# A change to a kernel

A Trainium2 kernel in Tile for eight cores. Each change is traced through the code before it is run; then its result is given, and at the end why.

## The inputs

From the reference program:

~~~python
D_MODEL = 2048
BATCH = 1
SEQ = 256
DEPTH = 1
CHUNK = 64
NORM_EPS = 1e-6
GDN_HEADS = 8
GDN_HEAD_DIM = 128
GDN_WIDTH = GDN_HEADS * GDN_HEAD_DIM
GDN_CONV = 4
ATT_HEADS = 8
ATT_HEAD_DIM = 128
ATT_WIDTH = ATT_HEADS * ATT_HEAD_DIM
ATT_LEFT_CHUNKS = 8
BAND = (ATT_LEFT_CHUNKS + 1) * CHUNK
REL_MAX = 256
REL_SIZE = REL_MAX + CHUNK
D_FF = 5504
IN_SPLIT = (GDN_WIDTH, GDN_WIDTH, GDN_WIDTH, GDN_WIDTH, GDN_HEADS, GDN_HEADS,
            ATT_WIDTH, ATT_WIDTH, ATT_WIDTH, D_MODEL, D_MODEL)
IN_WIDTH = sum(IN_SPLIT)
kernel_name = "hybrid_gdn_chunkattn_macaron_block"
_drawn_inputs = setup_float32
def setup_float32(seed: int = 0) -> dict:
    key = jax.random.key(0)
    ks = jax.random.split(key, 24)
    f32 = jnp.float32
    L = DEPTH
    nrm = lambda k, shape, fan_in: jax.random.normal(k, shape, f32) * (fan_in ** -0.5)
    gain = lambda k, shape: 1.0 + 0.02 * jax.random.normal(k, shape, f32)
    dt = jnp.exp(jax.random.uniform(ks[8], (L, GDN_HEADS), f32, math.log(1e-3), math.log(1e-1)))
    return {
        "x": jax.random.normal(ks[0], (BATCH, SEQ, D_MODEL), f32),
        "ffn1_norm": gain(ks[1], (L, D_MODEL)),
        "ffn1_w_gate": nrm(ks[2], (L, D_MODEL, D_FF), D_MODEL),
        "ffn1_w_up": nrm(ks[3], (L, D_MODEL, D_FF), D_MODEL),
        "ffn1_w_down": nrm(ks[4], (L, D_FF, D_MODEL), D_FF),
        "mix_norm": gain(ks[5], (L, D_MODEL)),
        "w_in": nrm(ks[6], (L, D_MODEL, IN_WIDTH), D_MODEL),
        "gdn_conv": nrm(ks[7], (L, GDN_CONV, 3 * GDN_WIDTH), GDN_CONV),
        "gdn_A_log": jnp.log(jax.random.uniform(ks[9], (L, GDN_HEADS), f32, 1.0, 16.0)),
        "gdn_dt_bias": dt + jnp.log(-jnp.expm1(-dt)),
        "gdn_out_norm": gain(ks[10], (L, GDN_HEAD_DIM)),
        "att_q_norm": gain(ks[11], (L, ATT_HEAD_DIM)),
        "att_k_norm": gain(ks[12], (L, ATT_HEAD_DIM)),
        "att_rel_bias": 0.1 * jax.random.normal(ks[13], (L, ATT_HEADS, REL_SIZE), f32),
        "w_branch_gdn": nrm(ks[14], (L, GDN_WIDTH, D_MODEL), GDN_WIDTH),
        "w_branch_att": nrm(ks[15], (L, ATT_WIDTH, D_MODEL), ATT_WIDTH),
        "w_out": nrm(ks[16], (L, D_MODEL, D_MODEL), D_MODEL),
        "ffn2_norm": gain(ks[17], (L, D_MODEL)),
        "ffn2_w_gate": nrm(ks[18], (L, D_MODEL, D_FF), D_MODEL),
        "ffn2_w_up": nrm(ks[19], (L, D_MODEL, D_FF), D_MODEL),
        "ffn2_w_down": nrm(ks[20], (L, D_FF, D_MODEL), D_FF),
    }
def setup_float32(seed=0):
    import zlib
    import numpy as np
    out = dict(_drawn_inputs(seed))
    spreads = {}
    factors = {'ffn1_norm': 5.903,
     'mix_norm': 5.132,
     'gdn_out_norm': 8.0,
     'att_q_norm': 8.0,
     'att_k_norm': 8.0,
     'att_rel_bias': 29.238,
     'ffn2_norm': 22.304}
    for name, (base, spread) in spreads.items():
        noise = np.random.default_rng([zlib.crc32(name.encode()), seed]).standard_normal(out[name].shape)
        drawn = base * np.exp(spread * noise) if base else spread * noise
        out[name] = __import__('jax').numpy.asarray(drawn.astype(out[name].dtype))
    for name, factor in factors.items():
        out[name] = (out[name] * factor).astype(out[name].dtype)
    return out
def setup_inputs():
    return {k: jnp.asarray(v).astype(jnp.bfloat16) for k, v in setup_float32(0).items()}
~~~

## The kernel

This version passes the check below. Parts that the changes do not touch are left out, as marked.

~~~python
import numpy as np
import concourse.bass as bass
from concourse import mybir
F32 = mybir.dt.float32
BF = mybir.dt.bfloat16
H16 = mybir.dt.float16
ACT = mybir.ActivationFunctionType
OP = mybir.AluOpType
AX = mybir.AxisListType
ALL = ("core_a", "core_b", "hbm")
T = 256
EPS = 1e-6
NF = 5
TAIL = 48
def input_shard_spec():
    col = (None, None, ALL)
    return {
        "ffn1_w_gate": col, "ffn1_w_up": col, "ffn1_w_down": col,
        "ffn2_w_gate": col, "ffn2_w_up": col, "ffn2_w_down": col,
        "w_branch_gdn": col, "w_branch_att": col, "w_out": col,
        "mix_norm": (None, ALL), "ffn2_norm": (None, ALL),
        "gdn_A_log": (None, ALL), "gdn_dt_bias": (None, ALL),
        "att_rel_bias": (None, ALL, None),
    }
def _tables():
    sel = np.zeros((8, 128, 2), np.float32)
    for p in range(8):
        for r in range(8):
            sel[p, r * 16 + p, 0] = 1
            sel[p, r * 16 + 8 + p, 1] = 1
    return sel
def kernel(tc, ins, outs):
    nc = tc.nc
    PE, DVE, SC, GP, SP = nc.tensor, nc.vector, nc.scalar, nc.gpsimd, nc.sync
    G = [list(range(8))]
    out = outs[0]
    tsel = _tables()
    sel_d = nc.inline_tensor(tsel.reshape(8 * 128, 2), name="sel_tab")
    pid = SP.partition_id()
    import contextlib
    with contextlib.ExitStack() as es:
        sb = es.enter_context(tc.sbuf_pool(name="sb", bufs=1))
        ps = es.enter_context(tc.psum_pool(name="ps", bufs=1))
        def S(shape, dt, name, tag=None, bufs=None):
            kw = {}
            if tag:
                kw["tag"] = tag
            if bufs:
                kw["bufs"] = bufs
            return sb.tile(shape, dt, name=name, **kw)
        cnt = [0]
        def acc():
            cnt[0] += 1
            return ps.tile([128, 2, T], F32, name=f"acc{cnt[0]}", tag="acc", bufs=4)
        def misc(shape=(128, 512), dt=F32):
            cnt[0] += 1
            return ps.tile(list(shape), dt, name=f"misc{cnt[0]}", tag="misc", bufs=3)
        def att(shape=(128, 512), dt=F32):
            cnt[0] += 1
            return ps.tile(list(shape), dt, name=f"att{cnt[0]}", tag="att", bufs=1)
        C = {"order": False}
        def pe(i):
            if C["order"]:
                dep(i, C.get("pe"), False)
                C["pe"] = i
            return i
        def mm(o, l, r, start, stop):
            return pe(PE.matmul(o, l, r, start=start, stop=stop))
        def mma(o, l, r, start, stop):
            return pe(PE.matmul(o, l, r, start=start, stop=stop, skip_group_check=True))
        def tr(o, i, ident):
            return pe(PE.transpose(o, i, ident))
        def dep(ins, on, sync=True):
            if on is not None:
                tc.add_manual_dep(ins.ins, on.ins.name, mybir.DependencyInfo(
                    mybir.DependencyClass.Sync if sync else mybir.DependencyClass.NoSync,
                    mybir.DependencyReason.DATA), reason="order")
        flight = []
        def load(dst, src, kb, on=None, window=2048, **kw):
            i = SP.dma_start(out=dst, in_=src, **kw)
            dep(i, on)
            tot = kb
            for j_, k_ in reversed(flight):
                if tot + k_ > window:
                    dep(i, j_)
                    break
                tot += k_
            flight.append((i, kb))
            return i
        xtt = S([128, 2, 2048], BF, "xt", tag="xa")
        xt = [xtt[:, t] for t in range(2)]
        n1r = S([16, 128], BF, "n1r")
        nrow = S([7, 128], BF, "nrow")
        def load_x(q):
            SP.dma_start(out=xtt[:, :, q * 512:(q + 1) * 512],
                         in_=ins["x"][0, :, q * 512:(q + 1) * 512].rearrange("(t p) c -> p t c", p=128))
        load_x(0)
        SP.dma_start(out=n1r[:], in_=ins["ffn1_norm"][0, :].rearrange("(k p) -> k p", p=128))
        MC = [(0, 384), (384, 304)]
        def load_gu(pre, i, nm, on=None, split=4, window=2048):
            o, n = MC[i]
            w = S([128, 16, n], BF, f"{pre}{nm}{i}", tag=f"w{nm}{i}")
            k = 16 // split
            parts = []
            for q in range(split):
                parts.append(lambda on=on, q=q: load(w[:, q * k:(q + 1) * k, :], ins[f"{pre}_w_{nm}"][0, q * k * 128:(q + 1) * k * 128, o:o + n]
                                              .rearrange("(k p) c -> p k c", p=128), 4 * n // split, on, window))
            return w, parts
        def issue(parts):
            for f in parts:
                f()
        def load_d(pre, p, on=None, window=2048):
            v = ins[f"{pre}_w_down"][0].rearrange("(r f) c -> f r c", r=8)
            n = 128 if p < NF else TAIL
            w = S([n, 8, 256], BF, f"{pre}dn{p}", tag=f"wdn{p}")
            load(w[:], v[p * 128:p * 128 + n], 512, on, window)
            return w
        K = {}
        def consts():
            SP.dma_start(out=nrow[0:2, :], in_=ins["mix_norm"][0, :].rearrange("(k p) -> k p", p=128))
            SP.dma_start(out=nrow[2:4, :], in_=ins["ffn2_norm"][0, :].rearrange("(k p) -> k p", p=128))
            for i, n in enumerate(("att_q_norm", "att_k_norm", "gdn_out_norm")):
                SP.dma_start(out=nrow[4 + i:5 + i, :], in_=ins[n][0:1, :])
            xo = S([128, 2, 256], BF, "xo")
            SP.dma_start(out=xo[:], in_=ins["x"][0, :, bass.ds(pid * 256, 256)].rearrange("(t p) c -> p t c", p=128))
            K.update(xo=xo)
        def consts_late():
            sel = S([128, 2], F32, "sel")
            SP.dma_start(out=sel[:], in_=sel_d[bass.ds(pid * 128, 128), :])
            alog = S([128, 1], BF, "alog")
            SP.dma_start(out=alog[:], in_=bass.AP(ins["gdn_A_log"], 0, [[0, 128], [1, 1]]), allow_slow_non_contiguous=True)
            dtb = S([128, 1], BF, "dtb")
            SP.dma_start(out=dtb[:], in_=bass.AP(ins["gdn_dt_bias"], 0, [[0, 128], [1, 1]]), allow_slow_non_contiguous=True)
            cwr = S([12, 128], BF, "cwr")
            for i in range(3):
                SP.dma_start(out=cwr[i * 4:i * 4 + 4, :], in_=ins["gdn_conv"][0, :, bass.ds(pid * 128 + i * 1024, 128)])
            rel = ins["att_rel_bias"]
            Ha = S([128, 128], BF, "Ha")
            Hb = S([128, 128], BF, "Hb")
            GP.memset(Ha[:], -1e30)
            SP.dma_start(out=Ha[0:64, 64:128], in_=bass.AP(rel, 0, [[1, 64], [1, 64]]))
            SP.dma_start(out=Ha[64:128, :], in_=bass.AP(rel, 0, [[1, 64], [1, 128]]))
            SP.dma_start(out=Hb[:], in_=bass.AP(rel, 64, [[1, 128], [1, 128]]))
            wab = S([128, 2, 16], BF, "wab")
            SP.dma_start(out=wab[:], in_=ins["w_in"][0][bass.ds(pid * 256, 256), 4096:4112].rearrange("(k p) c -> p k c", p=128))
            K.update(sel=sel, alog=alog, dtb=dtb, cwr=cwr, Ha=Ha, Hb=Hb, wab=wab)
        wg1, wu1 = [], []
        for i in range(2):
# ... lines 149 to 152 left out
            for q, (x_, y_) in enumerate(zip(gp_, up_)):
                issue([x_, y_])
                if i == 0 and q < 3:
                    load_x(q + 1)
        consts()
        wd1 = [load_d("ffn1", p, None, 1536) if p < 3 else None for p in range(6)]
        win = ins["w_in"][0]
        segs = {"gq": 0, "gk": 1024, "gv": 2048, "gz": 3072, "aq": 4112, "ak": 5136, "av": 6160}
        wi = {}
        xo = K["xo"]
        def load_seg(n, on=None, half=None):
            if n not in wi:
                if n == "av":
                    pr = S([128, 2, 16, 128], BF, "wi_vz", tag="wi_vz")
                    wi["av"], wi["gz"] = pr[:, 0], pr[:, 1]
                else:
                    wi[n] = S([128, 16, 128], BF, "wi_" + n, tag="wi_" + n)
            ks = slice(0, 16) if half is None else slice(half * 4, half * 4 + 4)
            load(wi[n][:, ks, :], win[ks.start * 128:ks.stop * 128, bass.ds(pid * 128 + segs[n], 128)]
                 .rearrange("(k p) c -> p k c", p=128), 1024 if half is None else 256, on)
        def load_gate(n, o, on=None):
            w = S([128, 16, 256], BF, "wi_" + n)
            load(w[:], win[:, bass.ds(pid * 256 + o, 256)].rearrange("(k p) c -> p k c", p=128), 1024, on)
            wi[n] = w
        wbr = {}
        def load_br(n, on=None):
            if not wbr:
                C["wbr"] = S([128, 2, 8, 256], BF, "wbr", tag="wx")
            w = C["wbr"][:, len(wbr)]
            load(w, ins["w_branch_" + n][0].rearrange("(h p) c -> p h c", p=128), 512, on)
            wbr[n] = w
        idb = S([128, 128], BF, "idb")
        GP.memset(idb[:], 1.0)
        GP.affine_select(out=idb[:], in_=idb[:], pattern=[[-1, 128]], compare_op=OP.is_equal, fill=0.0, base=0,
                         channel_multiplier=1)
        idf_t = S([128, 128], F32, "idf")
        GP.tensor_copy(out=idf_t[:], in_=idb[:])
        idf = idf_t[:]
        epsc = S([128, 1], F32, "epsc")
        GP.memset(epsc[:], EPS)
        idh_t = S([128, 128], H16, "idh")
        GP.tensor_copy(out=idh_t[:], in_=idb[:])
        idh = idh_t[:]
        U_t = S([128, 128], F32, "U")
        GP.memset(U_t[:], 1.0)
        GP.affine_select(out=U_t[:], in_=U_t[:], pattern=[[1, 128]], compare_op=OP.is_ge, fill=0.0, base=0,
                         channel_multiplier=-1)
        onesb = S([128, 128], BF, "onesb")
        GP.memset(onesb[:], 1.0)
        onesf = S([128, 128], F32, "onesf")
        GP.memset(onesf[:], 1.0)
        lnq = S([128, 1], F32, "lnq")
        GP.memset(lnq[:], float(-0.5 * np.log(128.0)))
        LN = lambda o, i, scale=1.0: sact(out=o, in_=i, func=ACT.Ln, bias=epsc[:], scale=scale)
        def rs(o, i, scale, tmp):
            LN(tmp, i, scale)
            return sact(out=o, in_=tmp, func=ACT.Exp, scale=-0.5)
        def sigmoid(v, src):
            sact(out=v, in_=src, func=ACT.Exp, scale=-1.0)
            sact(out=v, in_=v, func=ACT.Ln, bias=onesf[:, 0:1])
            sact(out=v, in_=v, func=ACT.Exp, scale=-1.0)
        tab = {"pre": None}
        def table(name, after=None):
            i = SC.preload_act_table_set(name)
            dep(i, after, False)
            tab["pre"] = i
        def sact(**kw):
            i = SC.activation(**kw)
            dep(i, tab["pre"], False)
            return i
        tn = ["L128", "L64", "U64", "L32", "U32", "Ld", "Ud", "caus", "J"]
        masks = S([128, len(tn), 128], BF, "masks")
        M = {n: masks[:, i, :] for i, n in enumerate(tn)}
        def make_masks():
            def asel(v, pattern, op, base, cm):
                GP.affine_select(out=v, in_=v, pattern=pattern, compare_op=op, fill=0.0, base=base, channel_multiplier=cm)
            GP.memset(masks[:, 0:5, :], 0.0)
            GP.memset(masks[:, 5:9, :], 1.0)
            GP.memset(M["L128"][64:128, 0:64], 1.0)
            for h in (0, 64):
                GP.memset(M["L64"][h + 32:h + 64, h:h + 32], 1.0)
                GP.memset(M["U64"][h:h + 32, h + 32:h + 64], 1.0)
            for n, c, lo in (("L32", 0, 16), ("U32", 1, 0)):
                v = M[n].rearrange("p (b h i) -> p b h i", h=2, i=16)[:, :, c, :]
                GP.memset(v, 1.0)
                asel(v, [[-32, 4], [0, 16]], OP.is_ge, -lo, 1)
                asel(v, [[32, 4], [0, 16]], OP.is_ge, lo + 15, -1)
            asel(M["Ld"], [[-1, 128]], OP.is_gt, 0, 1)
            asel(M["Ld"].rearrange("p (b i) -> p b i", i=16), [[16, 8], [0, 16]], OP.is_ge, 15, -1)
            asel(M["Ud"], [[1, 128]], OP.is_gt, 0, -1)
            asel(M["Ud"].rearrange("p (b i) -> p b i", i=16), [[-16, 8], [0, 16]], OP.is_ge, 0, 1)
            asel(M["caus"], [[1, 128]], OP.is_ge, 0, -1)
            asel(M["J"], [[1, 128]], OP.is_equal, -127, 1)
        make_masks()
        Jb = M["J"]
        table("natural_log_exp_and_others")
        warm = S([128, 512], BF, "warm", tag="ffu", bufs=2)
        DVE.memset(warm[:], 0.0)
        pw = att()
        for i in range(9):
            mm(pw[:], warm[:, 0:128], warm[:], start=True, stop=True)
        pn = misc((128, 16), BF)
        PE.transpose(pn[:], n1r[:], idb[0:16, 0:16])
        n1f = S([128, 16], F32, "n1f")
        DVE.tensor_copy(out=n1f[:], in_=pn[:])
        wt = S([128, 16, 112], BF, "wt")
        GP.memset(wt[:, :, 48:64], 0.0)
        hT = S([128, 16, T], BF, "hT", tag="big8a")
        for kg in range(4):
            p = misc((128, 4, T), BF)
            for k in range(4):
                kt = kg * 4 + k
                for t in range(2):
                    PE.transpose(p[:, k, t * 128:(t + 1) * 128], xt[t][:, kt * 128:(kt + 1) * 128], idb[:])
            for k in range(4):
                kt = kg * 4 + k
                if k % 2:
                    lastev = sact(out=hT[:, kt, :], in_=p[:, k, :], func=ACT.Copy, scale=n1f[:, kt:kt + 1])
                else:
                    DVE.tensor_scalar(out=hT[:, kt, :], in0=p[:, k, :], scalar1=n1f[:, kt:kt + 1], scalar2=None,
                                      op0=OP.mult)
        ssq0 = S([128, 2], F32, "ssq0")
        junk = S([128, 2048], BF, "junk", tag="act0")
        for t in range(2):
            dep(sact(out=junk[:], in_=xt[t], func=ACT.Square, accum_out=ssq0[:, t:t + 1]), lastev, False)
        def bcast_row(colap, dst):
            p = misc()
            for t in range(2):
                mm(p[:, t * 128:(t + 1) * 128], colap[:, t:t + 1].to_broadcast([128, 128]), idf, start=True, stop=True)
            DVE.tensor_copy(out=dst, in_=p[:, 0:256])
        rs0 = S([128, 2], F32, "rs0")
        tm0 = S([128, 2], F32, "tm0")
        last_exp = rs(rs0[:], ssq0[:], 1.0 / 2048, tm0[:])
        rbc1 = S([128, T], F32, "rbc1", tag="rbc13")
        bcast_row(rs0, rbc1[:])
        table("silu_and_others", last_exp)
        def ffn_up(pre, wg, wu, rhs_of, halves, rbc, cc, recvs, acts, after=None, mid=None):
            for gi_, ms in enumerate(((0, 1, 2), (3, 4, 5))):
                banks = {m: acc() for m in ms}
                started = set()
                def part(m, h, kts):
                    cs = slice(0, T) if h is None else slice(h * 128, (h + 1) * 128)
                    for kt in kts:
                        st = m not in started
                        started.add(m)
                        r = rhs_of(kt, h)
                        c = (m - ms[0]) * 128
                        if m < 5:
                            mma(banks[m][:, 0, cs], wg[gi_][:, kt, c:c + 128], r, st, kt == 15)
                            C["part"] = mma(banks[m][:, 1, cs], wu[gi_][:, kt, c:c + 128], r, False, kt == 15)
                        else:
                            mma(banks[m][0:112, 0, cs], wt[:, kt, :], r, st, kt == 15)
                if gi_ == 1:
                    for q in range(4):
                        qs = slice(q * 4, q * 4 + 4)
                        DVE.tensor_copy(out=wt[:, qs, 0:48], in_=wg[1][:, qs, 256:304])
                        DVE.tensor_copy(out=wt[:, qs, 64:112], in_=wu[1][:, qs, 256:304])
                    hs = [None]
                else:
                    hs = halves
                if pre == "f1":
                    for q in range(4):
                        for m in (ms if gi_ == 0 else (3, 4)):
                            part(m, None, range(q * 4, q * 4 + 4))
                    if gi_ == 1:
                        part(5, None, range(16))
                else:
                    for h in hs:
                        for m in ms:
                            part(m, h, range(16))
                        if h == 0:
                            mid(C["part"])
                for m in ms:
                    n = 128 if m < 5 else TAIL
                    g = S([n, T], F32, pre + f"g{m}", tag="ffg", bufs=2)
                    u = S([n, T], F32, pre + f"u{m}", tag="ffu", bufs=2)
                    a = S([n, T], BF, pre + f"a{m}", tag=f"ffa{m}")
                    gp = banks[m][0:n, 0, :]
                    up, rb = (banks[m][:, 1, :], rbc) if m < 5 else (banks[m][64:112, 0, :], rbc[64:112])
                    DVE.tensor_tensor(out=g[:], in0=gp, in1=rbc[0:n], op=OP.mult)
                    C["silu"] = sact(out=g[:], in_=g[:], func=ACT.Silu)
                    DVE.tensor_tensor(out=u[:], in0=up, in1=rb, op=OP.mult)
                    fin_ = DVE.tensor_tensor(out=a[:], in0=g[:], in1=u[:], op=OP.mult)
                    inc = cc.remote_dma_broadcast_einops(acts[m][:], a[:], remote_sem=recvs[m],
                                                         repeat="R p f -> S p R f")
                    cc.wait_inc(recvs[m], inc, acquire=[acts[m][:]])
                    if after:
                        after(m, fin_)
        def act_tiles(pre):
            return [S([128 if m < 5 else TAIL, 8, T], BF, f"{pre}act{m}", tag=f"act{m}") for m in range(6)]
        acts1 = act_tiles("f1")
        st1 = S([8, T], F32, "st1")
        abg = S([128, T], F32, "abg", tag="abg")
        oatt_all = S([128, 8, T], BF, "oatt_all", tag="of0")
        ogdn_all = S([128, 2, 8, 128], BF, "ogdn_all", tag="of1")
        x1t = S([128, 2, 8, T], BF, "x1t", tag="xa")
        x1all = [x1t[:, j] for j in range(2)]
        shared = acts1 + [x1t] + [st1, abg, oatt_all, ogdn_all]
        @contextlib.contextmanager
        def coll(shared, n):
            with tc.collective(replica_groups=G, shared_outs=[s_[:] for s_ in shared], sems=n) as cc:
                C["cc"], C["s"] = cc, list(cc.sems)
                yield cc
        def send(dst, src, pat="R p f -> S p R f"):
            s = C["s"].pop()
            d = dst if isinstance(dst, bass.AP) else dst[:]
            inc = C["cc"].remote_dma_broadcast_einops(d, src if isinstance(src, bass.AP) else src[:], remote_sem=s, repeat=pat)
            C["cc"].wait_inc(s, inc, acquire=[d])
        wg2, wu2, wd2 = [None] * 2, [None] * 2, [None] * 6
        with coll(shared, 13) as cc:
            recvs = [C["s"].pop() for _ in range(6)]
            def after1(m, on):
                if m >= 3:
                    wd1[m] = load_d("ffn1", m, on, 2048)
                if m == 5:
                    load_seg("gk")
                    consts_late()
                    load_seg("gq", None, 0)
                    load_seg("gq", None, 1)
            ffn_up("f1", wg1, wu1, lambda kt, h: hT[:, kt, :], [None], rbc1, cc, recvs, acts1, after1)
            sel, alog, dtb, cwr, Ha, Hb, wab = [K[n] for n in ("sel", "alog", "dtb", "cwr", "Ha", "Hb", "wab")]
            table("natural_log_exp_and_others", C["silu"])
            pn = misc((128, 7), BF)
            PE.transpose(pn[:], nrow[:], idb[0:7, 0:7])
            nf = S([128, 7], F32, "nf")
            DVE.tensor_copy(out=nf[:], in_=pn[:])
            nmixf, nf2f = nf[:, 0:2], nf[:, 2:4]
            xoT = S([128, 2, T], F32, "xoT")
            p = misc((128, 2, T), BF)
            for j in range(2):
                for t in range(2):
                    PE.transpose(p[:, j, t * 128:(t + 1) * 128], xo[:, t, j * 128:(j + 1) * 128], idb[:])
            DVE.tensor_copy(out=xoT[:], in_=p[:])
            yb = [acc(), acc()]
            C["order"] = True
            for p, j in ((0, 0), (0, 1), (1, 0), (1, 1), (2, 0), (2, 1), (3, 0), (3, 1), (4, 0), (5, 0), (4, 1), (5, 1)):
                for r in range(8):
                    mma(yb[j][:, 0, :], wd1[p][:, r, j * 128:(j + 1) * 128], acts1[p][:, r, :],
                        p == 0 and r == 0, p == 5 and r == 7)
            cwf = S([128, 3, 4], F32, "cwf")
            pcw = misc((128, 12), BF)
            PE.transpose(pcw[:], cwr[:], idb[0:12, 0:12])
            DVE.tensor_copy(out=cwf[:].rearrange("p s k -> p (s k)"), in_=pcw[:])
            dgt = S([128, 2048], BF, "dgt", tag="wdn0")
            dg = dgt[:].rearrange("p (a b) -> p a b", b=128)
            for s in range(3):
                for k in range(4):
                    DVE.tensor_scalar(out=dg[:, s * 4 + k, :], in0=idb[:], scalar1=cwf[:, s, k:k + 1], scalar2=None, op0=OP.mult)
            def residual_send(pre, yb, coef, base, normf, xall, st, with_ab=None, after=None):
                xT = base
                wc = S([128, 2], F32, pre + "wc")
                DVE.tensor_scalar(out=wc[:], in0=normf, scalar1=coef, scalar2=None, op0=OP.mult)
                xw = [S([128, T], F32, pre + f"xw{j}", tag="ffg", bufs=2) for j in range(2)]
                for j in range(2):
                    DVE.tensor_scalar(out=xw[j][:], in0=base[:, j, :], scalar1=normf[:, j:j + 1], scalar2=None,
                                      op0=OP.mult)
                pay = [S([128, T], BF, pre + f"pay{j}", tag=f"pay{j}") for j in range(2)]
                sq = S([128, 2, T], BF, pre + "sq", tag="sq")
                sp_ps = misc()
                if with_ab is not None:
                    ab_ps = misc()
                for j in range(2):
                    pi = DVE.scalar_tensor_tensor(out=pay[j][:], in0=yb[j][:, 0, :], scalar=wc[:, j:j + 1],
                                                  in1=xw[j][:], op0=OP.mult, op1=OP.add)
                    send(xall[j], pay[j])
                    if j == 0:
                        load_seg("gq", pi, 2)
                    DVE.scalar_tensor_tensor(out=xT[:, j, :], in0=yb[j][:, 0, :], scalar=coef, in1=base[:, j, :],
                                             op0=OP.mult, op1=OP.add)
                    sact(out=sq[:, j, :], in_=xT[:, j, :], func=ACT.Square)
                    mma(sp_ps[:, 0:256], onesb[:], sq[:, j, :], j == 0, j == 1)
                    if with_ab is not None:
                        mma(ab_ps[0:16, 0:256], with_ab[:, j, :], pay[j][:], j == 0, j == 1)
                ss = S([1, T], F32, pre + "ss", tag="ss")
                DVE.tensor_copy(out=ss[:], in_=sp_ps[0:1, 0:256])
                send(st, ss, "R p f -> S (R p) f")
                if with_ab is not None:
                    abp = S([16, T], F32, pre + "abp")
                    pi = DVE.tensor_copy(out=abp[:], in_=ab_ps[0:16, 0:256])
                    send(abg, abp, "R p f -> S (R p) f")
                if after:
                    after(1, pi)
                return xT
            def stats(st, rbc, on):
                p = misc()
                dep(mm(p[:, 0:256], onesf[0:8, :], st, start=True, stop=True), on, False)
                C["exp"] = rs(rbc, p[:, 0:256], 1.0 / 2048, rbc)
            def stats_col(pre, st):
                p = misc()
                for t in range(2):
                    mm(p[:, t:t + 1], st[:, t * 128:(t + 1) * 128], onesf[0:8, 0:1], start=True, stop=True)
                tm = S([128, 2], F32, pre + "tm")
                rc = S([128, 2], F32, pre + "rc")
                rs(rc[:], p[:, 0:2], 1.0 / 2048, tm[:])
                return rc
            def after_x1(j, on):
                load_seg("gq", on, 3)
                load_seg("gv")
                load_seg("aq")
            def keep_warm(n):
                p = att()
                for _ in range(n):
                    mm(p[:, 0:256], onesb[:], masks[:, 0:2, :], start=True, stop=True)
            x1T = residual_send("x1", yb, 0.5, xoT, nmixf, x1all, st1, wab, after_x1)
            for n in ("ak", "av", "gz"):
# ... lines 458 to 470 left out
            H = [slice(0, 128), slice(128, 256)]
            def first(bank):
                st = bank.name not in opened
                opened.add(bank.name)
                return st
            def proj(bank, h, w, j, rs_=range(8)):
                for r in rs_:
                    mma(bank[:, h, :], w[:, 2 * r + j, :], x1all[j][:, r, :], first(bank), j == 1 and r == 7)
            def projv(bank, h, w, j, t):
                for r in range(8):
                    mma(bank[:, h, H[t]], x1all[j][:, r, H[t]], w[:, 2 * r + j, :], first(bank), j == 1 and r == 7)
            units, done = [], set()
            def unit(name, size, fn):
                units.append((name, size, fn))
            def fill(n):
                while n > 0 and units:
                    name, size, fn = units.pop(0)
                    fn()
                    done.add(name)
                    n -= size
            def need(name):
                while name not in done:
                    assert units, name
                    fill(1)
            B = {}
            def bank(n):
                if n not in B:
                    B[n] = acc()
                return B[n]
            def proj_units(n, bn, h):
                for j in range(2):
                    for x in range(2):
                        unit(f"{n}{j}{x}", 4, lambda j=j, x=x: proj(bank(bn), h, wi[n], j, range(4 * x, 4 * x + 4)))
            AR = {}
            dsz = {F32: 4, BF: 2, H16: 2}
            def arena(name, tag, nbytes):
                AR[name] = [S([128, nbytes // 2], BF, "ar_" + name, tag=tag), 0, nbytes]
# ... lines 508 to 523 left out
            T_ = {}
            def att_norm():
                aqk = V("gq", F32, 2, 256)
                DVE.tensor_tensor(out=aqk, in0=B["C"][:], in1=rbc2[:].unsqueeze(1).to_broadcast([128, 2, T]), op=OP.mult)
                asq = V("gv", BF, 512)
                sact(out=asq, in_=aqk.rearrange("p s t -> p (s t)"), func=ACT.Square)
                T_.update(aqk=aqk, asq=asq)
            def att_norm2():
                p = att()
                mm(p[:], onesb[:], T_["asq"], start=True, stop=True)
                arn = V("gq", F32, 2, 256)
                arnf = arn.rearrange("p s t -> p (s t)")
                rs(arnf, p[:], 1.0 / 128, arnf)
                wqf = S([128, 2], F32, "wqf")
                DVE.tensor_scalar(out=wqf[:, 0:1], in0=nf[:, 4:5], scalar1=float(128 ** -0.5), scalar2=None, op0=OP.mult)
# ... lines 539 to 544 left out
            def att_v():
                vtok = S([128, 2, 128], H16, "vtok", tag="ffa3")
                for t in range(2):
                    DVE.tensor_scalar(out=vtok[:, t, :], in0=B["D"][:, 0, H[t]], scalar1=rc2[:, t:t + 1],
                                      scalar2=None, op0=OP.mult)
                T_["vtok"] = vtok
            def att_scores():
                aqh = T_["aqh"]
                p = att()
                sc = [p[:, 0:128], p[:, 128:384]]
                mma(sc[0], aqh[:, 0, H[0]], aqh[:, 1, H[0]], True, False)
                mma(sc[0], Ha[:], Jb, False, True)
                mma(sc[1], aqh[:, 0, H[1]], aqh[:, 1, :], False, False)
                mma(sc[1][:, H[0]], Hb[:], Jb, False, True)
                mma(sc[1][:, H[1]], Ha[:], Jb, False, True)
                T_["prb"] = []
                for qt in range(2):
# ... lines 562 to 564 left out
                    pr = V("gk", F32, (qt + 1) * 128)
                    sact(out=pr, in_=sc[qt], func=ACT.Exp, bias=nm[:], accum_out=l[:])
                    DVE.reciprocal(out=l[:], in_=l[:])
                    prb = S([128, (qt + 1) * 128], H16, f"prb{qt}")
                    DVE.tensor_scalar(out=prb[:], in0=pr, scalar1=l[:, 0:1], scalar2=None, op0=OP.mult)
                    T_["prb"].append(prb)
            def att_tr():
                pt = att((128, 3, 128), H16)
                for i, (qt, kb) in enumerate(((0, 0), (1, 0), (1, 1))):
                    tr(pt[:, i, :], T_["prb"][qt][:, H[kb]], idh)
                PT = S([128, 3, 128], H16, "PT")
                DVE.tensor_copy(out=PT[:], in_=pt[:])
                T_["PT"] = PT
            def att_out():
                vtok, PT = T_["vtok"], T_["PT"]
                p = att()
                mma(p[:, 0:128], vtok[:, 0, :], PT[:, 0, :], True, True)
                mma(p[:, 128:256], vtok[:, 0, :], PT[:, 1, :], False, False)
                mma(p[:, 128:256], vtok[:, 1, :], PT[:, 2, :], False, True)
                oatt = S([128, T], BF, "oatt", tag="ffa0")
                i = DVE.tensor_copy(out=oatt[:], in_=p[:, 0:256])
                send(oatt_all, oatt)
                g0p[1](i)
                u0p[1](i)
            def z_gate():
                zf = V("gv", F32, 256)
                DVE.tensor_tensor(out=zf, in0=B["A"][:, 1, :], in1=rbc2[:], op=OP.mult)
                ze = V("gv", F32, 256)
                sigmoid(ze, zf)
                DVE.scalar_tensor_tensor(out=zf, in0=zf, scalar=nf[:, 6:7], in1=ze, op0=OP.mult, op1=OP.mult)
                T_["zf"] = zf
            def gate_mm(h, n, c, j):
                b = bank(f"G{h}")[:].rearrange("p a (b t) -> p (a b) t", t=128)
                s = {"ga": 0, "gg": 2}[n] + c
                for r in range(8):
                    mma(b[:, s, :], wi[n][:, 2 * r + j, c * 128:c * 128 + 128], x1all[j][:, r, H[h]], first(bank(f"G{h}")),
                        j == 1 and r == 7)
            gates = {}
            def gate_fin(n, h):
                s_ = V("aq", F32, 2, 128)
                o = 0 if n == "ga" else 1
                DVE.tensor_tensor(out=s_, in0=B[f"G{h}"][:, o, :].rearrange("p (b t) -> p b t", t=128),
                                  in1=rbc2[:, H[h]].unsqueeze(1).to_broadcast([128, 2, 128]), op=OP.mult)
                sigmoid(s_, s_)
                gates[n, h] = s_
            def gate_units(h):
                for n in ("ga", "gg"):
                    for c in range(2):
                        for j in range(2):
                            unit(f"{n}{h}{c}{j}", 4, lambda n=n, c=c, j=j: gate_mm(h, n, c, j))
                    unit(f"{n}{h}", 0, lambda n=n: gate_fin(n, h))
# ... lines 616 to 643 left out
            nA = S([128, 1], F32, "nA")
            sact(out=nA[:], in_=alog[:], func=ACT.Exp)
            bsct = S([128, 2048], BF, "bsct", tag="wdn1")
            bscf = bsct[:]
# ... lines 648 to 652 left out
            def conv_in(n):
                s, b, h = src[n]
                DVE.tensor_tensor(out=xp[:, s, 4:4 + T], in0=B[b][:, h, :], in1=rbc2[:], op=OP.mult)
            def conv(n):
                s = src[n][0]
                cps[n] = misc()
                o = cps[n][:, 0:256]
                for k in range(4):
                    mma(o, dg[:, s * 4 + k, :], xp[:, s, k + 1:k + 1 + T], k == 0, k == 3)
            def silu(n):
                o = cps[n][:, 0:256]
                e = V("big", F32, 256)
                sigmoid(e, o)
                y[n] = V("s3", H16, 256)
                DVE.tensor_tensor(out=y[n], in0=e, in1=o, op=OP.mult)
            qk = {}
            sqs = bscf[:, 784:784 + 512]
            def l2sq(n):
                sq_ = sqs[:, 0:256] if n == "k" else sqs[:, 256:512]
                sact(out=sq_, in_=y[n], func=ACT.Square)
                return sq_
            def l2n(n, sq_):
                p = misc()
                mm(p[:, 0:256], onesb[:], sq_, start=True, stop=True)
                rn = V("big", F32, 256)
                LN(rn, p[:, 0:256])
                if n == "q":
                    sact(out=rn, in_=rn, func=ACT.Exp, scale=-0.5, bias=lnq[:])
                else:
                    sact(out=rn, in_=rn, func=ACT.Exp, scale=-0.5)
                qk[n] = V("s3", H16, 256)
                DVE.tensor_tensor(out=qk[n], in0=y[n], in1=rn, op=OP.mult)
# ... lines 685 to 687 left out
            for t in range(2):
                mm(psm[:, t * 2:t * 2 + 2], abg[:, t * 128:(t + 1) * 128], sel[:], start=True, stop=True)
            need("gq01")
            conv("k")
# ... lines 692 to 698 left out
            DVE.scalar_tensor_tensor(out=za[:], in0=zz[:], scalar=-1.0, in1=zz[:], op0=OP.mult, op1=OP.max)
            sact(out=za[:], in_=za[:], func=ACT.Exp, scale=-1.0)
            sact(out=za[:], in_=za[:], func=ACT.Ln, bias=onesf[:, 0:1])
            gneg = S([128, 2], F32, "gneg")
            DVE.scalar_tensor_tensor(out=gneg[:], in0=zz[:], scalar=0.0, in1=za[:], op0=OP.max, op1=OP.add)
# ... lines 704 to 713 left out
            U = U_t[:]
            mm(psm[:, 8:10], U, gc[:], start=True, stop=True)
            mm(psm[:, 10:12], onesf[:], gc[:], start=True, stop=True)
            Gc = S([128, 4], F32, "Gc")
            DVE.tensor_copy(out=Gc[:], in_=psm[:, 8:12])
            pg = misc()
            for t in range(2):
                mm(pg[:, t * 128:(t + 1) * 128], gc[:, t:t + 1].to_broadcast([128, 128]), U, start=True, stop=True)
            for t in range(2):
                mm(pg[:, 256 + t * 128:384 + t * 128], beta[:, t:t + 1].to_broadcast([128, 128]), idf, start=True, stop=True)
            pgG = pg[:, 0:256].rearrange("p (t i) -> p t i", t=2)
            pgB = pg[:, 256:512].rearrange("p (t i) -> p t i", t=2)
            bc2 = lambda m: m.unsqueeze(1).to_broadcast([128, 2, 128])
            d32 = V("s0", F32, 2, 128)
            for t in range(2):
                sact(out=d32[:, t, :], in_=pgG[:, t, :], func=ACT.Abs, scale=-1.0, bias=Gc[:, t:t + 1])
            E = V("s0", H16, 2, 128)
            sact(out=E, in_=d32, func=ACT.Exp, scale=-1.0)
            bU = V("s1", H16, 2, 128)
            DVE.tensor_tensor(out=bU, in0=pgB, in1=bc2(M["Ud"]), op=OP.mult)
# ... lines 734 to 747 left out
            for t in range(2):
                ts = slice(t * 128, (t + 1) * 128)
                mm(pk[:, ts], kT[:, ts], kT[:, ts], start=True, stop=True)
            kkv = pk[:, 0:256].rearrange("p (t i) -> p t i", t=2)
            PW = [V("s4", H16, 2, 2, 128) for _ in range(2)]
            XX = [V("s4", H16, 2, 2, 128) for _ in range(2)]
# ... lines 754 to 756 left out
            SC.copy(out=kks, in_=kkv)
            bc4 = idh.unsqueeze(1).unsqueeze(1).to_broadcast([128, 2, 2, 128])
            DVE.tensor_tensor(out=XX[0], in0=bc4, in1=PW[0], op=OP.subtract)
            eT = V("s2", H16, 2, 128)
# ... lines 761 to 764 left out
            def lm(n):
                for o, a_ in (("L", eL), ("U", eT)):
                    if n + o == "128U":
                        continue
                    EM[o + n] = V("s1" if n != "64" else "s0", H16, 2, 128)
                    GP.tensor_tensor(out=EM[o + n], in0=a_, in1=bc2(M[o + n]), op=OP.mult)
                    Lm[o + n] = V("s5", H16, 2, 128)
                    GP.tensor_tensor(out=Lm[o + n], in0=kks, in1=EM[o + n], op=OP.mult)
            def prod(lev, lhs, rhs):
                p = misc()
                pv = p[:].rearrange("p (s t i) -> p s t i", s=2, t=2)
                for sd in range(2):
                    for t in range(2):
                        mm(pv[:, sd, t], lhs[:, 1 - sd, t], rhs[:, sd, t], start=True, stop=True)
                return pv
            def power(lev):
                pv = prod(lev, PW[lev % 2], PW[lev % 2])
                for sd in range(2):
                    SC.copy(out=PW[(lev + 1) % 2][:, sd], in_=pv[:, sd])
            def accum(lev):
                pv = prod(lev, PW[lev % 2], XX[(lev + 1) % 2])
                DVE.tensor_tensor(out=XX[lev % 2], in0=pv, in1=XX[(lev + 1) % 2], op=OP.add)
# ... lines 787 to 816 left out
            for n in ("32", "64", "128"):
                last = n == "128"
                X = V("big", H16, 2, 128)
# ... lines 820 to 824 left out
                if not last:
                    Y = V("big", H16, 2, 128)
# ... lines 827 to 885 left out
            HT = V("s5", H16, 128)
# ... lines 887 to 896 left out
            def gdn_out(h):
                sact(out=osq[:, H[h]], in_=po[h][:, 0:128], func=ACT.Square)
                DVE.tensor_tensor(out=oz[:, H[h]], in0=po[h][:, 0:128], in1=zf[:, H[h]], op=OP.mult)
            def gdn_out2(h):
                pn2 = misc()
                mm(pn2[:, 0:128], onesb[:], osq[:, H[h]], start=True, stop=True)
                rs(orn[:, H[h]], pn2[:, 0:128], 1.0 / 128, orn[:, H[h]])
                i = DVE.tensor_tensor(out=og[h][:], in0=oz[:, H[h]], in1=orn[:, H[h]], op=OP.mult)
                send(ogdn_all[:, h], og[h])
                return i
# ... lines 907 to 923 left out
        def br_att():
            b = acc()
            for j in range(2):
                for r in range(8):
                    mma(b[:, j, :], wbr["att"][:, r, j * 128:(j + 1) * 128], oatt_all[:, r, :], first(b), r == 7)
            return b
        def br_gdn(h):
            b = acc()
            bv = b[:, :, 0:128]
            for j in range(2):
                for r in range(8):
                    mma(bv[:, j, :], wbr["gdn"][:, r, j * 128:(j + 1) * 128], ogdn_all[:, h, r, :], first(b), r == 7)
            t_ = V("ak", F32, 2, 128)
            DVE.tensor_tensor(out=t_, in0=bv, in1=gates["gg", h], op=OP.mult)
            i = DVE.tensor_tensor(out=mg[h][:], in0=t_, in1=t1[h], op=OP.add)
            send(mall[:, h].rearrange("p r j t -> p r (j t)"), mg[h][:].rearrange("p j t -> p (j t)"))
            return i
        t1 = [None, None]
        def att_gated(h):
            t1[h] = V("ak", F32, 2, 128)
            DVE.tensor_tensor(out=t1[h], in0=ba[:, :, H[h]], in1=gates["ga", h], op=OP.mult)
# ... lines 945 to 994 left out
        with tc.collective(replica_groups=G, shared_outs=[s[:] for s in acts2 + fin], sems=8) as cc:
            sems = list(cc.sems)
            recvs = [sems.pop() for _ in range(6)]
            def rhs2(kt, h):
                return x2all[:, :, kt // 2, kt % 2, :] if h is None else x2all[:, h, kt // 2, kt % 2, :]
            def mid(on):
                stats(st2[:].rearrange("r h t -> r (h t)"), rbc3[:], on)
                table("silu_and_others", C["exp"])
# ... lines 1003 to 1024 left out
~~~

## The check

Each version is built for the chip and then run in the instruction-level simulator with its race detector on. The run must end, and the outputs must be finite and agree with the reference within bounds. A version can fail by a data race, a semaphore race, a deadlock, NaN or inf, wrong values, a read of memory that it has not written, or a refusal by the build. The simulator fills memory that was never written with NaN and refuses most reads of bytes that still belong to an earlier tile. Tile gives a tile its slot at its first write; tiles of one tag take their slots in the order in which the code first writes them, while other ready work may be reordered; a deadlock over slots is found when the kernel is built.

## Change 1, to the kernel above

~~~diff
--- before.py
+++ after.py
@@ -58,7 +58,7 @@
         def att(shape=(128, 512), dt=F32):
             cnt[0] += 1
             return ps.tile(list(shape), dt, name=f"att{cnt[0]}", tag="att", bufs=1)
-        C = {"order": False}
+        C = {"order": True}
         def pe(i):
             if C["order"]:
                 dep(i, C.get("pe"), False)
@@ -177,7 +177,7 @@
         wbr = {}
         def load_br(n, on=None):
             if not wbr:
-                C["wbr"] = S([128, 2, 8, 256], BF, "wbr", tag="wx")
+                C["wbr"] = S([128, 2, 8, 256], BF, "wbr", tag="xa")
             w = C["wbr"][:, len(wbr)]
             load(w, ins["w_branch_" + n][0].rearrange("(h p) c -> p h c", p=128), 512, on)
             wbr[n] = w
@@ -252,45 +252,45 @@
         for i in range(9):
             mm(pw[:], warm[:, 0:128], warm[:], start=True, stop=True)
         pn = misc((128, 16), BF)
-        PE.transpose(pn[:], n1r[:], idb[0:16, 0:16])
+        tr(pn[:], n1r[:], idb[0:16, 0:16])
         n1f = S([128, 16], F32, "n1f")
         DVE.tensor_copy(out=n1f[:], in_=pn[:])
         wt = S([128, 16, 112], BF, "wt")
         GP.memset(wt[:, :, 48:64], 0.0)
         hT = S([128, 16, T], BF, "hT", tag="big8a")
-        for kg in range(4):
+        def x_part(kg):
             p = misc((128, 4, T), BF)
             for k in range(4):
                 kt = kg * 4 + k
                 for t in range(2):
-                    PE.transpose(p[:, k, t * 128:(t + 1) * 128], xt[t][:, kt * 128:(kt + 1) * 128], idb[:])
+                    tr(p[:, k, t * 128:(t + 1) * 128], xt[t][:, kt * 128:(kt + 1) * 128], idb[:])
             for k in range(4):
                 kt = kg * 4 + k
                 if k % 2:
-                    lastev = sact(out=hT[:, kt, :], in_=p[:, k, :], func=ACT.Copy, scale=n1f[:, kt:kt + 1])
+                    C["ev"] = sact(out=hT[:, kt, :], in_=p[:, k, :], func=ACT.Copy, scale=n1f[:, kt:kt + 1])
                 else:
                     DVE.tensor_scalar(out=hT[:, kt, :], in0=p[:, k, :], scalar1=n1f[:, kt:kt + 1], scalar2=None,
                                       op0=OP.mult)
-        ssq0 = S([128, 2], F32, "ssq0")
-        junk = S([128, 2048], BF, "junk", tag="act0")
-        for t in range(2):
-            dep(sact(out=junk[:], in_=xt[t], func=ACT.Square, accum_out=ssq0[:, t:t + 1]), lastev, False)
-        def bcast_row(colap, dst):
+        rbc1 = S([128, T], F32, "rbc1", tag="rbc13")
+        rs0 = S([128, 2], F32, "rs0")
+        def x_stats():
+            ssq0 = S([128, 2], F32, "ssq0")
+            junk = S([128, 2048], BF, "junk", tag="act0")
+            for t in range(2):
+                dep(sact(out=junk[:], in_=xt[t], func=ACT.Square, accum_out=ssq0[:, t:t + 1]), C["ev"], False)
+            tm0 = S([128, 2], F32, "tm0")
+            last_exp = rs(rs0[:], ssq0[:], 1.0 / 2048, tm0[:])
+            table("silu_and_others", last_exp)
+        def x_bcast():
             p = misc()
             for t in range(2):
-                mm(p[:, t * 128:(t + 1) * 128], colap[:, t:t + 1].to_broadcast([128, 128]), idf, start=True, stop=True)
-            DVE.tensor_copy(out=dst, in_=p[:, 0:256])
-        rs0 = S([128, 2], F32, "rs0")
-        tm0 = S([128, 2], F32, "tm0")
-        last_exp = rs(rs0[:], ssq0[:], 1.0 / 2048, tm0[:])
-        rbc1 = S([128, T], F32, "rbc1", tag="rbc13")
-        bcast_row(rs0, rbc1[:])
-        table("silu_and_others", last_exp)
+                mm(p[:, t * 128:(t + 1) * 128], rs0[:, t:t + 1].to_broadcast([128, 128]), idf, start=True, stop=True)
+            DVE.tensor_copy(out=rbc1[:], in_=p[:, 0:256])
         def ffn_up(pre, wg, wu, rhs_of, halves, rbc, cc, recvs, acts, after=None, mid=None):
             for gi_, ms in enumerate(((0, 1, 2), (3, 4, 5))):
                 banks = {m: acc() for m in ms}
                 started = set()
-                def part(m, h, kts):
+                def part(m, h, kts, xs=(0, 1)):
                     cs = slice(0, T) if h is None else slice(h * 128, (h + 1) * 128)
                     for kt in kts:
                         st = m not in started
@@ -298,8 +298,9 @@
                         r = rhs_of(kt, h)
                         c = (m - ms[0]) * 128
                         if m < 5:
-                            mma(banks[m][:, 0, cs], wg[gi_][:, kt, c:c + 128], r, st, kt == 15)
-                            C["part"] = mma(banks[m][:, 1, cs], wu[gi_][:, kt, c:c + 128], r, False, kt == 15)
+                            for x in xs:
+                                C["part"] = mma(banks[m][:, x, cs], (wg, wu)[x][gi_][:, kt, c:c + 128], r, st and x == 0,
+                                                kt == 15)
                         else:
                             mma(banks[m][0:112, 0, cs], wt[:, kt, :], r, st, kt == 15)
                 if gi_ == 1:
@@ -310,12 +311,21 @@
                     hs = [None]
                 else:
                     hs = halves
-                if pre == "f1":
+                if pre == "f1" and gi_ == 0:
                     for q in range(4):
-                        for m in (ms if gi_ == 0 else (3, 4)):
+                        if q < 3:
+                            x_part(q + 1)
+                        else:
+                            x_stats()
+                        for x in range(2):
+                            for m in ms:
+                                part(m, None, range(q * 4, q * 4 + 4), (x,))
+                    x_bcast()
+                elif pre == "f1":
+                    for q in range(4):
+                        for m in (3, 4):
                             part(m, None, range(q * 4, q * 4 + 4))
-                    if gi_ == 1:
-                        part(5, None, range(16))
+                    part(5, None, range(16))
                 else:
                     for h in hs:
                         for m in ms:
@@ -345,7 +355,7 @@
         abg = S([128, T], F32, "abg", tag="abg")
         oatt_all = S([128, 8, T], BF, "oatt_all", tag="of0")
         ogdn_all = S([128, 2, 8, 128], BF, "ogdn_all", tag="of1")
-        x1t = S([128, 2, 8, T], BF, "x1t", tag="xa")
+        x1t = S([128, 2, 8, T], BF, "x1t")
         x1all = [x1t[:, j] for j in range(2)]
         shared = acts1 + [x1t] + [st1, abg, oatt_all, ogdn_all]
         @contextlib.contextmanager
@@ -369,11 +379,12 @@
                     consts_late()
                     load_seg("gq", None, 0)
                     load_seg("gq", None, 1)
+            x_part(0)
             ffn_up("f1", wg1, wu1, lambda kt, h: hT[:, kt, :], [None], rbc1, cc, recvs, acts1, after1)
             sel, alog, dtb, cwr, Ha, Hb, wab = [K[n] for n in ("sel", "alog", "dtb", "cwr", "Ha", "Hb", "wab")]
             table("natural_log_exp_and_others", C["silu"])
             pn = misc((128, 7), BF)
-            PE.transpose(pn[:], nrow[:], idb[0:7, 0:7])
+            tr(pn[:], nrow[:], idb[0:7, 0:7])
             nf = S([128, 7], F32, "nf")
             DVE.tensor_copy(out=nf[:], in_=pn[:])
             nmixf, nf2f = nf[:, 0:2], nf[:, 2:4]
@@ -381,17 +392,16 @@
             p = misc((128, 2, T), BF)
             for j in range(2):
                 for t in range(2):
-                    PE.transpose(p[:, j, t * 128:(t + 1) * 128], xo[:, t, j * 128:(j + 1) * 128], idb[:])
+                    tr(p[:, j, t * 128:(t + 1) * 128], xo[:, t, j * 128:(j + 1) * 128], idb[:])
             DVE.tensor_copy(out=xoT[:], in_=p[:])
             yb = [acc(), acc()]
-            C["order"] = True
             for p, j in ((0, 0), (0, 1), (1, 0), (1, 1), (2, 0), (2, 1), (3, 0), (3, 1), (4, 0), (5, 0), (4, 1), (5, 1)):
                 for r in range(8):
                     mma(yb[j][:, 0, :], wd1[p][:, r, j * 128:(j + 1) * 128], acts1[p][:, r, :],
                         p == 0 and r == 0, p == 5 and r == 7)
             cwf = S([128, 3, 4], F32, "cwf")
             pcw = misc((128, 12), BF)
-            PE.transpose(pcw[:], cwr[:], idb[0:12, 0:12])
+            tr(pcw[:], cwr[:], idb[0:12, 0:12])
             DVE.tensor_copy(out=cwf[:].rearrange("p s k -> p (s k)"), in_=pcw[:])
             dgt = S([128, 2048], BF, "dgt", tag="wdn0")
             dg = dgt[:].rearrange("p (a b) -> p a b", b=128)
~~~

### Trace

**Step 1. The hunks in order.**
- - `C = {"order": True}`: a PE instruction made through `pe` while `C["order"]` is True is chained by a NoSync edge, now from the first warm-up matmul on.
- `load_br`: the `wbr` tile moves from tag `wx` to tag `xa`.
- `PE.transpose` becomes `tr` for `pn`, the x transposes, `nrow`, `xo` and `cwr`, so these join the chain.
- The x transposes become `x_part(kg)`, using a misc bank, `hT` and `C["ev"]`.
- The sum of squares becomes `x_stats()`, using `ssq0`, `junk` (tag `act0`), `tm0`, `rs0` and the silu table. The broadcast becomes `x_bcast()`, using misc and `rbc1`.
- `part` gains `xs`; `st and x == 0` guards the start flag.
- The f1 branch for `gi_ == 0` calls `x_part(q + 1)`, `x_stats()`, the parts by x, then `x_bcast()`.
- `x1t` loses tag `xa` and gets its own.
- `x_part(0)` now stands inside `with coll(shared, 13)`.
- The later `C["order"] = True` is deleted.

**Step 2. Does the PE chain contradict a data dependency?** Code order is: nine warm-up matmuls into `pw`, the `pn` transpose, `x_part(0)`, then for q=0 `x_part(1)` and the parts on kt 0..3; for q=1 `x_part(2)` and kt 4..7; for q=2 `x_part(3)` and kt 8..11; for q=3 `x_stats` and kt 12..15; then `x_bcast`. Parts of trip q read `hT[:, 4q..4q+3]`, written by `x_part(q)`, which is one trip earlier. The evacuations in `x_part` are ScalarE and VectorE work and wait on no later PE instruction. `load_x(1..3)` is issued among the weight loads, whose printed dependencies are on earlier loads. The chain runs forward here.

**Step 3. Do the split gate and up passes keep the accumulation?** Each `acc` tile is 2 × 256 × 4 = 2048 bytes, one bank. For m=0, q=0, x=0, kt=0: `st` is True, so the matmul into `banks[0][:, 0]` starts and clears the bits of the whole bank. kt 1..3 accumulate. Then x=1, kt=0: `m not in started` is False, so the flag is False and the columns of half 1 have clear bits. The Trainium skill's PSUM page states that such a write overwrites and sets the bits, so half 1 begins correctly. In the last trip, q=3, kt=15 carries stop. For group 1 and ffn2, `xs=(0, 1)` gives start on x=0 only. Sums are unaffected.

**Step 4. Do the PSUM slots suffice?** Three `acc` tiles of four are open in group 0. The misc tag has three banks, and `pn`, four x tiles and the `x_bcast` tile rotate through them; each is emptied by work that needs no later PE instruction. Group 1 takes `acc` tile 4 at once, while tiles 5 and 6 need group 0's evacuation. That evacuation multiplies by `rbc`, hence needs `x_bcast`, which is earlier in the chain. No cycle arises from PSUM.

**Step 5. Are the moved names written before use?** `C["ev"]` is set in `x_part(3)` during q=2, before `x_stats` at q=3. `rs0` is written in `x_stats`, then read in `x_bcast`. `rbc1` is written in `x_bcast` before the loop that reads `rbc[0:n]`. The silu table is ordered after `last_exp`, and the Silu calls come later in code with `tab["pre"]` updated. The x_part Copy activations were made earlier, under the ln/exp table. In these names nothing is read early.

**Step 6. Tag `xa` and space.** `xt` holds 2 × 2048 × 2 = 8192 bytes; `wbr` holds 2 × 8 × 256 × 2 = 8192 bytes; `x1t` holds the same. The slot of `xa` is of one size for both. `x1t` adds 8 KiB and `wx` drops 8 KiB if nothing hidden uses `wx`; the total cannot be formed. The last reads of `xt` are in `x_stats`; the calls of `load_br` are left out, but nothing printed before that point calls it. `x1t` leaves `xa`; it is in `shared`, and `xt` is now read after the collective has opened.

**Step 7. Which other tile now used inside the collective shares a tag with a shared tile?** `junk = S([128, 2048], BF, "junk", tag="act0")` is in `x_stats`, which is called in `ffn_up`, inside the `with`. `acts1[0]` is `S([128, 8, T], BF, "f1act0", tag="act0")`, 4096 bytes like `junk`, and the pool has `bufs=1`. `acts1` is in `shared`, handed to `tc.collective(... shared_outs=...)` at entry. Peers write into these bytes, so a core must own them before it announces them ready. Thus the entry is the point where `acts1[0]` takes its slot.

Before the change the order was: `junk` written, read and released, then the collective opened and `acts1[0]` took `act0`. After the change the collective opens first, so `acts1[0]` takes `act0`, then `junk` asks for it.

**Step 8. When could `junk` get the slot?** `acts1[0]` is released after its last reader, the down matmul `acts1[p][:, r, :]` with p=0. Those matmuls follow, in the PE chain, `x_bcast` and all of `ffn_up`, and their data comes from `a = g * u`, where `g` uses `rbc1`. `rbc1` needs `rs0`, `rs0` needs `ssq0`, and `ssq0` is the `accum_out` of the activation that writes `junk`. So `junk` waits for the release of `acts1[0]`, and that release waits for `junk`. No reordering breaks this: both the data path and the chain close it.

**Step 9. Could the entry not claim the slot?** If `acts1[0]` took its slot only at the first `remote_dma_broadcast_einops`, then `junk` would come first in code and release in time. The printed lines do not show the inside of `tc.collective`. The removal of `x1t` from `xa` fits only the claim at entry: with a late claim, `xt` would long be free before `send(xall[j], ...)`. `rbc1`, `ssq0`, `tm0` and `rs0` share no tag with a shared tile, so `junk` is the one left behind.

**Step 10. Weighing.** The accumulation flags, the PE chain, the PSUM rotation and the moved reads close. The `act0` tag does not: the slot is owned by a shared output from the collective's entry, and its second user sits on the path to that output's own data. On that reading the cycle is certain on every schedule and would be met when the build assigns slots. The forecast is a deadlock, with the remaining doubt in the moment of the claim.

Verdict before the run: it deadlocks (chance of passing: 23 in 100).

### Result

The version deadlocked.

~~~text
concourse.bass_interp.DeadlockException: Deadlock detected!
Tile junk_345 (needed by I-346, InstActivation from kernel.py::220) is waiting for a slot of tag 'act0' of pool 'sb' (bufs=1); all of that tag's slots are held by f1act0_203.
Tile bsct_773 (needed by I-774, InstMemset from kernel.py::659) is waiting for a slot of tag 'wdn1' of pool 'sb' (bufs=1); all of that tag's slots are held by ffn1dn1_139.
If the tiles on a line above must be live at the same time, raise bufs= for their tag or give some of them another tag.
Core 0, ins I-347, InstActivation from kernel.py::220 deadlocked waiting for instruction I-346, InstActivation from kernel.py::220 to complete in instruction I-347
Core 0, ins I-349, InstActivation from kernel.py::220 deadlocked waiting for instruction I-346, InstActivation from kernel.py::220 to complete in instruction I-349
Core 0, ins I-351, InstLoadActFuncSet from kernel.py::216 deadlocked waiting for instruction I-350, InstActivation from kernel.py::220 to start in instruction I-351
Core 0, ins I-377, InstMatmult from kernel.py::68 deadlocked waiting for instruction I-350, InstActivation from kernel.py::220 to complete in instruction I-377
Core 0, ins I-378, InstMatmult from kernel.py::68 deadlocked waiting for instruction I-350, InstActivation from kernel.py::220 to complete in instruction I-378
Core 0, ins I-378, InstMatmult from kernel.py::68 deadlocked waiting for instruction I-377, InstMatmult from kernel.py::68 to start in instruction I-378
Core 0, ins I-379, InstTensorCopy from kernel.py::288 deadlocked waiting for instruction I-378, InstMatmult from kernel.py::68 to complete in instruction I-379
Core 0, ins I-379, InstTensorCopy from kernel.py::288 deadlocked waiting for instruction I-377, 
~~~

## Trying a fix

Steps 7 and 8 found this fault: `junk_345` waits for tag `act0`, held by `f1act0_203`. The line for `bsct_773`, held off by `ffn1dn1_139`, follows from the blocked down matmuls. Tag `wdn3` is free until `after1` loads its first weights.

~~~diff
--- before.py
+++ after.py
@@ -276,5 +276,5 @@
         def x_stats():
             ssq0 = S([128, 2], F32, "ssq0")
-            junk = S([128, 2048], BF, "junk", tag="act0")
+            junk = S([128, 2048], BF, "junk", tag="wdn3")
             for t in range(2):
                 dep(sact(out=junk[:], in_=xt[t], func=ACT.Square, accum_out=ssq0[:, t:t + 1]), C["ev"], False)
~~~

`junk` takes 2048 × 2 = 4096 bytes, as does `ffn1dn3` with 8 × 256 × 2, so `wdn3` does not grow. Its Square activations need only `xt` and `C["ev"]`, and `ffn1dn3` is first written after them, at m = 3. The remaining risk is a hidden use of `xa`, where `wbr` now stands, or the space total with `x1t` on its own tag. Chance of passing: 77 in 100.

The patched version passed the check.

The run confirms that the changed tag lets the build finish and the check pass; the patched version was not run on a chip. The patch cures the fault, keeps the whole change and gives up no overlap, since `ffn1dn3` already waits through `fin_` for data that needs the Squares. By the printed lines tag `wdn5` would serve as well, but it was not run. "need only `xt` and `C["ev"]`" is false: `sact` also orders them after `tab["pre"]`.

## Why change 1 failed

The rule is that a shared output of a collective holds its slot from entry, so with `bufs=1` a later tile of its tag must not stand on the way to that output's release. It comes from the slot rule together with the build's message. Before the change, the Squares stood ahead of `with coll(shared, 13)`, so `junk` had taken and freed the slot before the collective opened.

On a chip. The build stops while the instructions are being ordered, so no program exists and nothing reaches a chip.

The trace in hindsight. Step 7 decided it: it asked which tile moved into the collective shares a tag with a shared output. Step 8 then followed the data back to the release of `acts1[0]`.

One detail of step 7 is false: it says that `junk` was read before the change, but no printed line reads `junk`; only the `accum_out` of its activation is used. The verdict does not rest on it.

Step 9 rested on a guess: that entry to the collective claims the slots of its shared outputs, argued from `x1t` leaving `xa`. The message bears it out, since the slot is held while `junk` waits. Its claim that the move of `x1t` "fits only the claim at entry" is too strong: the same diff puts `wbr` on `xa`, which could be another reason for `x1t` to leave, and the calls of `load_br` are left out. Step 6 left the use of `xa` by `load_br` and the space total open because lines are left out. The patched version keeps both and passes, so neither is a fault in this check.

To carry over. When work is moved inside a collective, compare the tag of every tile it writes with the tags of `shared_outs`, which hold their slots from entry. If one matches and the shared tiles leave no slot of that tag free, as at `bufs=1`, check whether the shared tile's release depends on that moved work.
